# A change to a kernel

A Trainium2 kernel in Tile for eight cores. Each change is traced through the code before it is run; then its result is given, and at the end why.

## The inputs

From the reference program:

~~~python
D_MODEL = 1024
BATCH = 1
SEQ = 1024
DEPTH = 1
HEAD_DIM = 64
ROPE_THETA = 10000.0
EPS = 1e-6
ATTN_SCALE = HEAD_DIM ** -0.5
Q_BLOCK = 128
DSA_HEADS = 8
DSA_Q_RANK = 256
DSA_KV_RANK = 128
IDX_HEADS = 8
IDX_DIM = 64
IDX_SCALE = IDX_HEADS ** -0.5 * IDX_DIM ** -0.5
DSA_TOPK_MAX = 256
NSA_HEADS = 8
NSA_KV_HEADS = 2
NSA_GROUP = NSA_HEADS // NSA_KV_HEADS
CMP_BLOCK = 32
CMP_STRIDE = 16
SLC_BLOCK = 64
SLC_COUNT = 16
WINDOW = 512
FORCE_BONUS = 1e4
MIX_WIDTH = DSA_HEADS * HEAD_DIM + NSA_HEADS * HEAD_DIM
IN_SIZES = (DSA_Q_RANK, DSA_KV_RANK, IDX_DIM, IDX_HEADS,
            NSA_HEADS * HEAD_DIM, 3 * 2 * NSA_KV_HEADS * HEAD_DIM, NSA_HEADS * 3)
IN_WIDTH = sum(IN_SIZES)
MEM_LEN = 256
XATTN_HEADS = 4
XATTN_HEAD_DIM = 128
D_FF = 4 * D_MODEL
kernel_name = "hybrid_dsa_nsa_memory_block"
~~~

The reference program's inputs, by name, type and shape, before any split over the cores:

~~~text
x: bfloat16 [1, 1024, 1024]
mem: bfloat16 [1, 256, 1024]
norm1_g: bfloat16 [1, 1024]
w_in: bfloat16 [1, 1024, 1760]
dsa_cq_g: bfloat16 [1, 256]
dsa_ckv_g: bfloat16 [1, 128]
w_dsa_uq: bfloat16 [1, 256, 512]
w_dsa_ukv: bfloat16 [1, 128, 128]
w_idx_q: bfloat16 [1, 256, 512]
idx_k_ln_g: bfloat16 [1, 64]
idx_k_ln_b: bfloat16 [1, 64]
dsa_qn_g: bfloat16 [1, 64]
dsa_kn_g: bfloat16 [1, 64]
nsa_cmp_pe: bfloat16 [1, 2, 32, 64]
w_nsa_cmp: bfloat16 [1, 2, 32, 64, 64]
nsa_qn_g: bfloat16 [1, 64]
nsa_kn_g: bfloat16 [1, 3, 64]
w_out: bfloat16 [1, 1024, 1024]
norm2_g: bfloat16 [1, 1024]
mem_norm_g: bfloat16 [1, 1024]
w_xq: bfloat16 [1, 1024, 512]
w_xk: bfloat16 [1, 1024, 512]
w_xv: bfloat16 [1, 1024, 512]
xq_norm_g: bfloat16 [1, 128]
xk_norm_g: bfloat16 [1, 128]
w_xo: bfloat16 [1, 512, 1024]
norm3_g: bfloat16 [1, 1024]
w_ff_in: bfloat16 [1, 1024, 4096]
w_ff_out: bfloat16 [1, 4096, 1024]
~~~

## The kernel

This version passes the check below. Parts that the changes do not touch are left out, as marked.

~~~python
import numpy as np
import concourse.bass as bass
import concourse.tile as tile
from concourse import mybir
F32 = mybir.dt.float32
F16 = mybir.dt.float16
BF16 = mybir.dt.bfloat16
ALU = mybir.AluOpType
ACT = mybir.ActivationFunctionType
AX = mybir.AxisListType
NEG = -1.0e30
EPS = 1e-6
NITER = 12
NWARM = 8
ALLC = [list(range(8))]
def input_shard_spec():
    return {
        "mem": (None, "hbm", None),
        "w_xk": (None, None, ("core_a", "core_b")),
        "w_xv": (None, None, ("core_a", "core_b")),
    }
def _bf16(a):
    import ml_dtypes
    return np.ascontiguousarray(a, dtype=np.float32).astype(ml_dtypes.bfloat16)
def _tables():
    inv = (10000.0 ** (-np.arange(32) / 32)).astype(np.float32)
    def cs(pos):
        ang = pos.astype(np.float32)[:, None] * inv[None]
        c, s = np.cos(ang), np.sin(ang)
        return np.concatenate([c, c, -s, s], -1).astype(np.float32)
# ... lines 31 to 58 left out
    shared = np.concatenate([rep.reshape(128, 1024), rept.reshape(128, 1024), np.eye(128, dtype=np.float32), hm], -1)
    sharedf = np.concatenate([np.eye(128, dtype=np.float32), ropec, np.broadcast_to(255.0 - np.arange(9, dtype=np.float32), (128, 9))], -1)
    return rope, _bf16(core), _bf16(shared), sharedf
def kernel(tc, ins, outs):
# ... lines 63 to 70 left out
    V, S, G, T, Y = nc.vector, nc.scalar, nc.gpsimd, nc.tensor, nc.sync
    pid = nc.partition_id()
    x_d, mem_d = ins["x"][0], ins["mem"][0]
    w = {k: ins[k][0] for k in ins if k not in ("x", "mem")}
    S.preload_act_table_set("natural_log_exp_and_others")
    with tc.sbuf_pool(name="pp", bufs=1) as pp, tc.psum_pool(name="ps", bufs=1) as ps:
        cnt = [0]
        def P(shape, dt, name, pool=pp, tag=None, bufs=1):
            cnt[0] += 1
            return pool.tile(shape, dt, name=f"{name}_{cnt[0]}", tag=tag or f"{name}_{cnt[0]}", bufs=bufs)
        def PS(n, dt=F32, tag="a", bufs=2):
            cnt[0] += 1
            return ps.tile([128, n], dt, name=f"ps{tag}_{cnt[0]}", tag=f"ps{tag}", bufs=bufs)
        def row_bc(dst, ap1d, n, eng):
            eng.dma_start(out=dst, in_=ap1d.rearrange("(o n) -> o n", o=1).broadcast_to([128, n]))
        shared = P([128, 2184], BF16, "shared")
        sharedf = P([128, 265], F32, "sharedf")
# ... lines 88 to 99 left out
        MKV = P([128, 8, 256], F16, "MKV")
# ... lines 101 to 103 left out
        def rstd_of(ss, n, dim, pool, name, parts=128, newton=False):
            r = P([128, n], F32, name + "r", pool)
            if not newton:
                S.activation(r[0:parts], ss, ACT.Ln, scale=1.0 / dim, bias=epsc[0:parts])
                S.activation(r[0:parts], r[0:parts], ACT.Exp, scale=-0.5)
                return r
            a = P([128, n], F32, name + "a", pool)
            V.tensor_scalar(a[:], ss, 1.0 / dim, EPS, op0=ALU.mult, op1=ALU.add)
            l = P([128, n], F32, name + "l", pool)
            S.activation(l[:], a[:], ACT.Ln)
            S.activation(r[:], l[:], ACT.Exp, scale=-0.5)
            y2 = P([128, n], F32, name + "y2", pool)
            V.tensor_tensor(y2[:], r[:], r[:], op=ALU.mult)
            V.tensor_tensor(y2[:], y2[:], a[:], op=ALU.mult)
            V.tensor_scalar(y2[:], y2[:], -0.5, 1.5, op0=ALU.mult, op1=ALU.add)
            V.tensor_tensor(r[:], r[:], y2[:], op=ALU.mult)
            return r
        pb_cm = tc.sbuf_pool(name="pb", bufs=1)
        pb = pb_cm.__enter__()
        pa_cm = tc.sbuf_pool(name="pa", bufs=1, side="right")
        ap = pa_cm.__enter__()
        w_in = P([128, 8, 1760], BF16, "w_in", ap, tag="win")
# ... lines 126 to 130 left out
        S.dma_start(out=idb[:], in_=shared_d[:, 2048:2176])
        def w_in_load(a, b):
            Y.dma_start(out=w_in[:, :, a:b], in_=w["w_in"][:, a:b].rearrange("(k p) n -> p k n", p=128))
# ... lines 134 to 145 left out
        def gld(slot, ap1d, n=64):
            row_bc(hg[:, slot:slot + n // 64, :].rearrange("p a b -> p (a b)"), ap1d, n, G)
# ... lines 148 to 167 left out
        m8 = P([128, 4096], BF16, "m8", tag="wxA")
        mem, gm = m8[:, 0:1024], m8[:, 1024:2048]
        wxkv = m8[:, 2048:4096].rearrange("p (k n) -> p k n", k=8)
        dm, wm = core[:, 0:128], core[:, 128:256]
# ... lines 172 to 187 left out
        tpos = P([128, 8, 8, 16], F16, "tpos", pb, tag="tpos")
        hgs = P([128, 2, 64], F32, "hgs", pb)
        K2 = P([128, 2, 1024], F16, "K2", pb)
        Q2 = P([128, 8, 128], F16, "Q2", pb)
        G.memset(Q2[0:64, :, 64:128], 0.0)
        G.memset(Q2[64:128, :, 0:64], 0.0)
        xg32 = P([128, 1024], F32, "xg32", pb, tag="rl", bufs=2)
        xhr = P([128, 1024], BF16, "xhr", ap, tag="r2a")
        xlr = P([128, 1024], BF16, "xlr", ap)
        ss1 = P([128, 1], F32, "ss1", ap)
# ... lines 198 to 201 left out
        def x_tr(i, row, hf):
            xtp[i, hf] = PS(512, BF16, "a")
            for k in range(4):
                kk = 4 * hf + k
                T.transpose(xtp[i, hf][:, k * 128:(k + 1) * 128], row[:, kk * 128:(kk + 1) * 128], idb[:])
            S.copy(xT[i][:, 4 * hf:4 * hf + 4, :].rearrange("p a b -> p (a b)"), xtp[i, hf][:])
        for hf in range(2):
            V.tensor_tensor(xhr[:, halves[hf]], x_sb[:, halves[hf]], g1[:, halves[hf]], op=ALU.mult)
# ... lines 210 to 213 left out
        G.iota(tpos[:], [[128, 8], [1, 8], [8, 16]], base=0, channel_multiplier=0, allow_small_or_imprecise_dtypes=True)
        G.tensor_scalar(hgs[:], hg[:, 6:8, :], 0.125, None, op0=ALU.mult)
        proj = P([128, 1760], F32, "proj", ap)
        chunks = [(0, 456), (968, 1376), (1376, 1760), (456, 968)]
        pj = [PS(512, F32, "p", 4) for _ in range(4)]
        def proj_mm(ci, hls=(0, 1), ks=range(8)):
            a, b = chunks[ci]
            for hl in hls:
                for k in ks:
                    T.matmul(pj[ci][:, 0:b - a], xT[hl][:, k, :], w_in[:, k, a:b], start=(k == 0 and hl == 0), stop=(k == 7 and hl == 1))
        def proj_evac(ci, act):
            a, b = chunks[ci]
            if act:
                S.activation(proj[:, a:b], pj[ci][:, 0:b - a], ACT.Copy, scale=rs1[:, 0:1])
            else:
                V.tensor_scalar(proj[:, a:b], pj[ci][:, 0:b - a], rs1[:, 0:1], None, op0=ALU.mult)
        kvn = proj[:, 968:1736].rearrange("p (b k g d) -> p b k g d", b=3, k=2, g=2)
        def rope_apply(dst, src, n, eng, table, parts=128, tmp=None):
            c2 = table[0:parts, 0:64].unsqueeze(1).broadcast_to([parts, n, 64])
            en = "g" if eng is G else "v"
            t1, t2 = tmp or [P([128, n, 64], F32, f"rp{i}", ap, tag=f"rp{i}{en}_{n}") for i in (1, 2)]
            eng.tensor_tensor(t1[0:parts], src, c2, op=ALU.mult)
            for half in range(2):
                s = table[0:parts, 64 + 32 * half:96 + 32 * half].unsqueeze(1).broadcast_to([parts, n, 32])
                eng.tensor_tensor(t2[0:parts, :, 32 * half:32 * half + 32], src[:, :, 32 - 32 * half:64 - 32 * half], s, op=ALU.mult)
            eng.tensor_tensor(dst, t1[0:parts], t2[0:parts], op=ALU.add)
        khl = P([128, 9, 2, 64], F16, "khl", ap)
        ktl = P([128, 10, 128], F16, "ktl", ap)
        KI = P([128, 8, 128], F16, "KI", ap)
        KR = P([128, 8, 5, 128], F16, "KR", ap)
        VG = P([128, 8, 5, 65], F16, "VG", pb)
        CP = P([128, 8, 256], F32, "CP", tag="wxB")
        KB = P([128, 5, 8, 8, 16], F16, "KB", pb)
        KBv = KB[:].rearrange("p s k r q -> p s (k r q)")
        KIv = P([128, 8, 8, 16], F16, "KIv", pb, tag="KIv")
# ... lines 249 to 264 left out
        for hf in range(2):
            proj_mm(0, (0,), range(4 * hf, 4 * hf + 4))
            x_tr(1, xlr, hf)
            if hf == 0:
                S.activation(sqj[:], x_sb[:], ACT.Square, accum_out=ss1[:])
        rs1 = rstd_of(ss1[:], 1, 1024, ap, "rs1", newton=True)
        proj_mm(0, (1,))
        proj_evac(0, False)
        S.activation(j2[:], proj[:, 0:256], ACT.Square, accum_out=st[:, 0:1])
        S.activation(j3[:], proj[:, 256:384], ACT.Square, accum_out=st[:, 1:2])
        V.tensor_reduce(mu[:], proj[:, 384:448], axis=AX.X, op=ALU.add)
        V.tensor_scalar(mu[:], mu[:], 1.0 / 64, None, op0=ALU.mult)
        V.tensor_scalar(ki[:, 0, :], proj[:, 384:448], mu[:, 0:1], None, op0=ALU.subtract)
        V.tensor_tensor(kis[:], ki[:, 0, :], ki[:, 0, :], op=ALU.mult)
        V.tensor_reduce(kiv_[:], kis[:], axis=AX.X, op=ALU.add)
        V.tensor_scalar(st[:, 1:2], st[:, 1:2], 2.0, None, op0=ALU.mult)
        gwi = proj[:, 448:456]
# ... lines 282 to 284 left out
        G.tensor_scalar(gsg[:], gwi, 0.0, 2.0, op0=ALU.is_ge, op1=ALU.mult)
        G.tensor_scalar(gsg[:], gsg[:], -1.0, None, op0=ALU.add)
        G.tensor_copy(gwb[:], gsg[:])
        G.tensor_tensor(gwa[:], gwi, gsg[:], op=ALU.mult)
# ... lines 289 to 298 left out
        ccl = P([128, 3, 128], F16, "ccl", ap)
        S.copy(cch[:].rearrange("p a b -> p (a b)"), ccp[:, 0:384])
        V.tensor_tensor(ccl[:].rearrange("p a b -> p (a b)"), ccp[:, 0:384], cch[:].rearrange("p a b -> p (a b)"), op=ALU.subtract)
        G.tensor_copy(khl[:, 6:8, 0, :], kvn[:, 0, 0])
# ... lines 303 to 307 left out
        G.tensor_tensor(ki[:, 0, :], ki[:, 0, :], hg[:, 4, :], op=ALU.mult)
        G.tensor_tensor(ki[:, 0, :], ki[:, 0, :], hg[:, 5, :], op=ALU.add)
        qh_, qr_ = [None] * 3, [None] * 3
        qh_[0] = (P([128, 8, 2, 64], F16, "qh0", ap)[:], P([128, 8, 64], F16, "ql0", ap)[:])
        qr_[0] = P([128, 8, 64], F32, "qr0", ap)[:]
        q2 = P([128, 7040], F32, "q2", ap, tag="win")
        qh_[2] = (q2[:, 0:512].bitcast(F16).rearrange("p (h b d) -> p h b d", h=8, b=2), q2[:, 512:768].bitcast(F16).rearrange("p (h d) -> p h d", h=8))
        qr_[2] = q2[:, 1024:1536].rearrange("p (h d) -> p h d", h=8)
        qraw2 = q2[:, 1536:2048].rearrange("p (h d) -> p h d", h=8)
        qsq2 = q2[:, 2048:3072].rearrange("p (j h d) -> p j h d", j=2, h=8)
        qsq1 = P([128, 8, 64], F32, "qsq1", pb, tag="KIv")
        kr = P([128, 5, 64], F32, "kr", ap)[:]
        kh = P([128, 5, 64], F32, "kh", ap)[:]
        khs = kr
        qraw1 = P([128, 8, 64], F32, "qraw1", pb)
        kvs = P([128, 128], F32, "kvs", ap)
        qT = [None, None, None]
        def q_proj(j):
            qp = PS(512, F32, "p", 4)
            n_ = 0
            for t in (cch, ccl):
                for k in range(2):
                    T.matmul(qp[:], t[:, k, :], w_uq[:, k, j * 512:(j + 1) * 512], start=(n_ == 0), stop=(n_ == 3))
                    n_ += 1
            return qp[:].rearrange("p (h d) -> p h d", h=8)
        def q_hilo(j, src, eng, hicopy):
            rope_apply(qr_[j], src, 8, eng, rope)
            hicopy(qh_[j][0], qr_[j].unsqueeze(2).broadcast_to([128, 8, 2, 64]))
            eng.tensor_tensor(qh_[j][1], qr_[j], qh_[j][0][:, :, 0], op=ALU.subtract)
        def q_tr(j, evs, tag="p", nb=4, also=None, hls=(0, 1)):
            pair = qT[j] = qT[j] or []
            for hl in hls:
                tp = PS(1024, F16, tag, nb)
                n_ = 64 if hl else 128
                for h in range(8):
                    T.transpose(tp[0:n_, h * 128:(h + 1) * 128], qh_[j][1][:, h] if hl else qh_[j][0][:, h].rearrange("p a b -> p (a b)"), id16[:])
                if hl == 0 and also:
                    also(tp[:].rearrange("p (h b q) -> p b h q", h=8, b=8))
                dst = P([128, 8, 8, 16], F16, f"qT{j}{hl}", pb, tag=f"qT{j}{hl}")
                evs[hl](dst[0:n_], tp[0:n_].rearrange("p (h b q) -> p b h q", h=8, b=8))
                pair.append(dst[:].rearrange("p b h q -> p b (h q)"))
        qi_ps = q_proj(0)
        kvp = PS(512, F32, "p", 4)
        T.matmul(kvp[:, 0:128], cch[:, 2, :], w_ukv[:], start=True, stop=False)
# ... lines 352 to 361 left out
        for s_ in range(2):
            T.transpose(ktp2[:, s_ * 128:(s_ + 1) * 128], khl[:, 6 + s_].rearrange("p a b -> p (a b)"), id16[:])
            T.transpose(ktp2[0:64, (2 + s_) * 128:(3 + s_) * 128], khl[:, 8, s_], id16[:])
        S.copy(ktl[:, 6:8].rearrange("p a b -> p (a b)"), ktp2[:, 0:256])
        S.copy(ktl[0:64, 8:10].rearrange("p a b -> p (a b)"), ktp2[0:64, 256:512])
        proj_mm(3, (0,))
        V.tensor_tensor(qraw1[:], qi_ps, gwa[:].unsqueeze(2).broadcast_to([128, 8, 64]), op=ALU.mult)
        rope_apply(qr_[0], qraw1[:], 8, V, rope)
        V.tensor_copy(qh_[0][0], qr_[0].unsqueeze(2).broadcast_to([128, 8, 2, 64]))
        V.tensor_tensor(qh_[0][1], qr_[0], qh_[0][0][:, :, 0], op=ALU.subtract)
        V.tensor_tensor(wsel[:], gpw[:, 0:64].rearrange("p (b c) -> p b c", b=8), hm.unsqueeze(1).broadcast_to([128, 8, 8]), op=ALU.mult)
        V.tensor_reduce(wq[:], wsel[:], axis=AX.X, op=ALU.add)
        ktp0 = PS(1024, F16, "a")
        T.transpose(ktp0[:, 0:128], khl[:, 5].rearrange("p a b -> p (a b)"), id16[:])
        S.copy(ktl[:, 5], ktp0[:, 0:128])
        i0 = cg_.remote_dma_broadcast_einops(KI[:], ktl[:, 5, :], remote_sem=s0, repeat="R p f -> S p R f")
        cg_.wait_inc(s0, i0, acquire=[KI[:]])
        for t in (m8[0:1, 0:1], m8[0:1, 1024:1025], m8[0:1, 2048:2049], xg[0:1, 0, 0:1], core[0:1, 0:1], gB[0:1, 0, 0:1]):
            G.memset(t, 0.0)
        Y.dma_start(out=mem, in_=mem_d)
        row_bc(gm, w["mem_norm_g"], 1024, Y)
        Y.dma_start(out=wxkv[:, :, 0:128], in_=w["w_xk"].rearrange("(k p) n -> p k n", p=128))
        Y.dma_start(out=wxkv[:, :, 128:256], in_=w["w_xv"].rearrange("(k p) n -> p k n", p=128))
        row_bc(xg[:, 1, :], w["xk_norm_g"], 128, Y)
        row_bc(xg[:, 0, :], w["xq_norm_g"], 128, Y)
        Y.dma_start(out=core[:], in_=core_d[bass.ds(pid, 1), :, :].rearrange("o p f -> (o p) f"))
        row_bc(gB[:, 0, :], w["norm2_g"], 1024, Y)
        row_bc(gB[:, 1, :], w["norm3_g"], 1024, Y)
        pep = PS(1024, BF16, "a")
        peT = P([64, 8], BF16, "peT", ap)
        T.transpose(pep[0:64, 0:8], pe_r[:], idb[0:8, 0:8])
        S.copy(peT[:], pep[0:64, 0:8])
        S.copy(kvs[:], kvp[:, 0:128])
        kx = kvn[:, 1:3, 0]
        kss = P([128, 5], F32, "kss", ap)
        kh4 = kh[:, 0:4].rearrange("p (a b) d -> p a b d", a=2)
        S.activation(khs[:, 0:4].rearrange("p (a b) d -> p a b d", a=2), kx, ACT.Square)
        S.activation(khs[:, 4], kvs[:, 0:64], ACT.Square)
        q_tr(0, [S.copy, V.tensor_copy], "a", 2)
        cst = PS(512, F32, "p", 4)
        for kv in range(2):
            for j in range(4):
                T.matmul(cst[0:1, kv * 64:(kv + 1) * 64], peT[:, kv * 4 + j:kv * 4 + j + 1], wcmp[0:64, kv, j, :], start=(j == 0), stop=(j == 3))
        csb = P([1, 2, 2, 64], F32, "csb", ap)
        S.copy(csb[:], cst[0:1, 0:128].rearrange("p (k d) -> p k d", k=2).unsqueeze(2).broadcast_to([1, 2, 2, 64]))
        G.tensor_tensor(selw, rept, wq[:].unsqueeze(2).broadcast_to([128, 8, 128]), op=ALU.mult)
        V.tensor_reduce(kss[:], khs, axis=AX.X, op=ALU.add)
        proj_mm(3, (1,))
        V.tensor_copy(KIv[:], KI[:].rearrange("p r (k q) -> p k r q", k=8))
        KIf = KIv[:].rearrange("p k r q -> p (k r q)")
        proj_evac(3, True)
        rk = rstd_of(kss[:], 5, 64, ap, "rk")
        rls = {}
        def ix_qk(bs):
            sp = PS(1024, F32, "a")
            rl = P([128, 2, 1024], F16, "rl", pb, tag="rl", bufs=2)
            o = 0
            for b in bs:
                nk = 128 * (b + 1)
                for c0 in range(0, nk, 512):
                    c1 = min(nk, c0 + 512)
                    st_ = (o + c0) % 512 == 0
                    T.matmul(sp[:, o + c0:o + c1], qT[0][0][:, b, :], KIf[:, c0:c1], start=st_, stop=False, skip_group_check=True)
                    T.matmul(sp[:, o + c0:o + c1], qT[0][1][0:64, b, :], KIf[0:64, c0:c1], start=False, stop=True, skip_group_check=True)
                rls[b] = (rl, o)
                o += nk
            S.activation(rl[:, 0, 0:o], sp[:, 0:o], ACT.Relu)
            return lambda: V.scalar_tensor_tensor(rl[:, 1, 0:o], sp[:, 0:o], 0.0, rl[:, 0, 0:o], op0=ALU.max, op1=ALU.subtract)
        def ix_sum(b):
            nk = 128 * (b + 1)
            rl, o = rls[b]
            for hl in range(2):
                for c0 in range(0, nk, 512):
                    c1 = min(nk, c0 + 512)
                    T.matmul(scp[c0 // 512][:, 0:c1 - c0], selw[:, b, :], rl[:, hl, o + c0:o + c1], start=(b == 7 and hl == 0), stop=(b == c0 // 128 and hl == 1), skip_group_check=True)
        scp = [PS(512, F32, "p", 4) for _ in range(2)]
        lo7 = ix_qk([7])
        qss = P([128, 2, 8], F32, "qss", pb)
        qnv = proj[:, 456:968].rearrange("p (h d) -> p h d", h=8)
        S.activation(qsq2[:, 1], qnv, ACT.Square)
        V.tensor_reduce(qss[:, 1], qsq2[:, 1], axis=AX.X, op=ALU.add)
        lo6 = ix_qk([6])
        cp = PS(512, F32, "p", 4)
        T.matmul(cp[0:63, 0:256], ones1[:, 0:63], csb[:].rearrange("p a b c -> p (a b c)"), start=True, stop=False, skip_group_check=True)
        for kv in range(2):
            for g in range(2):
                for j in range(4):
                    o_ = cp[0:63, kv * 128 + g * 64:kv * 128 + g * 64 + 64]
                    if kv == 0:
                        T.matmul(o_, ktl[:, 6 + g, j:j + 125:2], wcmp[:, 0, j, :], start=False, stop=(j == 3), skip_group_check=True)
                    else:
                        T.matmul(o_, ktl[0:64, 8 + g, j:j + 125:2], wcmp[0:64, 1, j, :], start=False, stop=(j == 3), skip_group_check=True)
        G.tensor_copy(vrow[:, 0:2, 0:64], kvn[:, 1, 1])
        G.tensor_copy(vrow[:, 2:4, 0:64], kvn[:, 2, 1])
        G.tensor_copy(vrow[:, 4, 0:64], kvs[:, 64:128])
        i2 = cg_.remote_dma_broadcast_einops(VG[:].rearrange("p k a b -> p k (a b)"), vrow[:].rearrange("p a b -> p (a b)"), remote_sem=s2, repeat="R (kb ii) f -> S (R ii) kb f", sizes=dict(ii=16))
        V.tensor_tensor(kh4, kx, rk[:, 0:4].rearrange("p (a b) -> p a b", a=2).unsqueeze(3).broadcast_to([128, 2, 2, 64]), op=ALU.mult)
        V.scalar_tensor_tensor(kh[:, 4], kvs[:, 0:64], rk[:, 4:5], hg[:, 3, :], op0=ALU.mult, op1=ALU.mult)
        V.tensor_tensor(kh4, kh4, hg[:, 1:3, :].unsqueeze(2).broadcast_to([128, 2, 2, 64]), op=ALU.mult)
        rq2 = rstd_of(qss[:, 1], 8, 64, ap, "rq2")
        lo7()
        G.tensor_tensor(qraw2, qnv, rq2[:].unsqueeze(2).broadcast_to([128, 8, 64]), op=ALU.mult)
        G.tensor_tensor(qraw2, qraw2, hgs[:, 1:2, :].broadcast_to([128, 8, 64]), op=ALU.mult)
        cpm = P([128, 256], F32, "cpm", ap, tag="cpm")
        S.copy(cpm[0:63], cp[0:63, 0:256])
        i3 = cg_.remote_dma_broadcast_einops(CP[0:63], cpm[0:63], remote_sem=s3, repeat="R p f -> S p R f")
        rope_apply(qr_[2], qraw2, 8, G, rope, tmp=[q2[:, c:c + 512].rearrange("p (h d) -> p h d", h=8) for c in (3072, 3584)])
        lo6()
        rope_apply(kr, kh, 5, V, rope)
        V.tensor_copy(khl[:, 0:5, 0, :], kr)
        V.tensor_tensor(khl[:, 0:5, 1, :], kr, khl[:, 0:5, 0, :], op=ALU.subtract)
        lo5 = ix_qk([5])
        ix_sum(7)
        ktp = PS(1024, F16, "a")
        for s_ in range(5):
            T.transpose(ktp[:, s_ * 128:(s_ + 1) * 128], khl[:, s_].rearrange("p a b -> p (a b)"), id16[:])
        S.copy(ktl[:, 0:5].rearrange("p a b -> p (a b)"), ktp[:, 0:640])
        i1 = cg_.remote_dma_broadcast_einops(KR[:].rearrange("p r a b -> p r (a b)"), ktl[:, 0:5, :].rearrange("p a b -> p (a b)"), remote_sem=s1, repeat="R p f -> S p R f")
        G.tensor_copy(qh_[2][0], qr_[2].unsqueeze(2).broadcast_to([128, 8, 2, 64]))
        G.tensor_tensor(qh_[2][1], qr_[2], qh_[2][0][:, :, 0], op=ALU.subtract)
        ix_sum(6)
        lo5()
        lo4 = ix_qk([4])
        ix_sum(5)
        lo4()
        mrow = P([128, 1024], F16, "mrow", ap, tag="r2a")
        G.tensor_tensor(mrow[:], mem, gm, op=ALU.mult)
        cg_.wait_inc(s2, i2, acquire=[VG[:]])
        cg_.wait_inc(s3, i3, acquire=[CP[0:63]])
        cg_.wait_inc(s1, i1, acquire=[KR[:]])
        for s_ in range(2, 5):
            G.tensor_copy(KB[:, s_], KR[:, :, s_, :].rearrange("p r (k q) -> p k r q", k=8))
        ix_qk3 = ix_qk([3])
        ix_sum(4)
        ix_qk3()
        lo2 = ix_qk([2, 0, 1])
        lo2()
        ix_sum(3)
        sc = P([128, 1024], F32, "sc", pb)
        am2 = P([128, 2], F32, "am2", pb)
        def sc_half(c):
            V.tensor_tensor(sc[:, c * 512:(c + 1) * 512], scp[c][:], fmm[:, c * 512:(c + 1) * 512], op=ALU.add)
            V.tensor_reduce(am2[:, c:c + 1], scp[c][:], axis=AX.X, op=ALU.max, apply_absolute_value=True)
        sc_half(1)
        def q2_copy(t):
            for g in range(2):
                S.copy(Q2[64 * g:64 * g + 64].rearrange("p b (h q) -> p b h q", h=8)[:, :, 4 * g:4 * g + 4], t[64 * g:64 * g + 64, :, 4 * g:4 * g + 4])
        q_tr(2, [S.copy, S.copy], also=q2_copy)
        ix_sum(2)
        ix_sum(1)
        ix_sum(0)
        mss = P([128, 1], F32, "mss", ap)
        mj = P([128, 1024], BF16, "mj", ap, tag="junk")
        S.activation(mj[:], mem, ACT.Square, accum_out=mss[:])
        rm = rstd_of(mss[:], 1, 1024, pb, "rm")
        V.tensor_scalar(ge[:], proj[:, 1736:1760], -1.0, 80.0, op0=ALU.mult, op1=ALU.min)
        S.activation(ge[:], ge[:], ACT.Exp)
        V.tensor_scalar(ge[:], ge[:], 1.0, None, op0=ALU.add)
        V.reciprocal(gw[:], ge[:])
        gw16 = P([128, 24], F16, "gw16", ap)
        V.tensor_copy(gw16[:], gw[:])
        for s_ in range(2):
            V.tensor_copy(KB[:, s_], KR[:, :, s_, :].rearrange("p r (k q) -> p k r q", k=8))
        sc_half(0)
        for g in range(2):
            Y.dma_start(out=K2[64 * g:64 * g + 64, 0], in_=KBv[0:64, g])
        def lob(kind, b):
            return max(0, b - 4) if kind == "win" else 0
        negms = {k: P([128, 8], F16, f"negm_{k}", pb) for k in ("slc", "win", "dsa", "cmp")}
        KS = {"slc": [0, 1], "win": [2, 3], "dsa": [4]}
        qd_ps = q_proj(1)
        S.copy(qraw1[:], qd_ps)
        S.activation(qsq1[:], qraw1[:], ACT.Square)
        gp = PS(256, F32, "p", 4)
        for b in range(8):
            T.matmul(gp[:, b * 24:(b + 1) * 24], rep[:, b, :], gw16[:], start=True, stop=True)
        gps = P([128, 8, 24], F32, "gps", pb)
        S.copy(gps[:].rearrange("p a b -> p (a b)"), gp[:, 0:192])
        for g in range(2):
            Y.dma_start(out=K2[64 * g:64 * g + 64, 1], in_=KBv[0:64, 2 + g])
        mT = P([128, 8, 128], F16, "mT", pb, tag="qT00")
        mp = PS(1024, F16, "p", 4)
        for k in range(8):
            T.transpose(mp[:, k * 128:(k + 1) * 128], mrow[:, k * 128:(k + 1) * 128], id16[:])
        cgm.__exit__(None, None, None)
        pa_cm.__exit__(None, None, None)
        w1_cm = tc.sbuf_pool(name="w1p", bufs=1, side="right", reuse_waits="tile")
        w1p = w1_cm.__enter__()
        W1 = [P([128, 4096], BF16, f"W1{k}", w1p) for k in range(6)]
        KLd = P([128, 4, 1024], F16, "KLd", w1p, tag="W16")
        KL4 = P([128, 4, 1024], F16, "KL4", w1p, tag="W17")
        pc_cm = tc.sbuf_pool(name="pc", bufs=1, reuse_waits="tile")
        ap = pc_cm.__enter__()
        Y.dma_start(out=KL4[64:65].rearrange("p a b -> p (a b)"), in_=ones_d[:, 0:4096])
        Y.dma_start(out=KLd[96:97].rearrange("p a b -> p (a b)"), in_=ones_d[:, 0:4096])
        KL = [KL4[0:65, i] for i in range(4)]
        Y.dma_start(out=KL4[0:64, 0:2], in_=KBv[0:64, 0:2])
        Y.dma_start(out=KL4[0:64, 2:4], in_=KBv[0:64, 2:4])
        wxq = P([128, 8, 512], BF16, "wxq", pp, tag="wxA")
        wod = P([128, 4, 1024], BF16, "wod", ap)
        won = P([128, 4, 1024], BF16, "won", pp, tag="wxB")
        Y.dma_start(out=won[:], in_=w["w_out"][512:1024, :].rearrange("(k p) n -> p k n", p=128))
        Y.dma_start(out=wod[:], in_=w["w_out"][0:512, :].rearrange("(k p) n -> p k n", p=128))
        Y.dma_start(out=wxq[:], in_=w["w_xq"].rearrange("(k p) n -> p k n", p=128))
        for bp in range(4):
            Y.dma_start(out=KLd[0:64, bp], in_=KBv[0:64, 4])
        for k in range(4):
            Y.dma_start(out=W1[k][:], in_=w["w_ff_in"][k * 128:(k + 1) * 128, :])
        amax = P([128, 1], F32, "amax", pb)
        psc = P([128, 1], F32, "psc", pb)
        inv = P([128, 1], F32, "inv", pb)
        V.tensor_scalar(amax[:], am2[:, 0:1], am2[:, 1:2], 1e-30, op0=ALU.max, op1=ALU.max)
        V.tensor_scalar(psc[:], amax[:], 1.001, None, op0=ALU.mult)
        V.reciprocal(inv[:], psc[:])
        s16 = P([128, 1024], F16, "s16", pb)
        V.tensor_scalar(s16[:], sc[:], inv[:, 0:1], -4.0, op0=ALU.mult, op1=ALU.max)
        V.tensor_scalar(psc[:], amax[:], -(2.0 ** -36), None, op0=ALU.mult)
        kcr = CP[0:63, 0, 0:128].rearrange("p (g d) -> p g d", g=2)
# ... lines 580 to 595 left out
        def search(it, fill=None):
            half = 2.0 ** -(it + 1)
            cn = cns[:, it:it + 1]
            sg = P([128, 1], F32, "sg", pb, tag="sg")
            V.tensor_scalar(junk, s16[:], mid[:, 0:1], 0.0, op0=ALU.is_ge, op1=ALU.add, accum_out=cn)
            if fill:
                fill()
            V.tensor_scalar(sg[:], cn, 255.5, 0.5, op0=ALU.is_ge, op1=ALU.subtract)
            V.scalar_tensor_tensor(mid[:], sg[:], 2.0 * half, mid[:], op0=ALU.mult, op1=ALU.add)
        def max_pass(kind, b):
            l0 = 128 * lob(kind, b)
            nk = 128 * (b + 1) - l0
            sp = PS(1024, F32, "a")
            for c0 in range(0, nk, 512):
                c1 = min(nk, c0 + 512)
                st_ = True
                if kind == "dsa":
                    T.matmul(sp[:, c0:c1], QM[0:96, b, :], KLd[0:96, b // 2, c0:c1], start=True, stop=True, skip_group_check=True)
                    continue
                if kind == "win" and b >= 4 and c0 == 0:
                    T.matmul(sp[:, 0:128], idb[:], wm, start=True, stop=False, skip_group_check=True)
                    st_ = False
                if c1 == nk:
                    T.matmul(sp[:, nk - 128:nk], idb[:], dm, start=st_, stop=False, skip_group_check=True)
                    st_ = False
                T.matmul(sp[:, c0:c1], Q2[:, b, :], K2[:, int(kind == "win"), l0 + c0:l0 + c1], start=st_, stop=True, skip_group_check=True)
            return lambda: V.tensor_reduce(negms[kind][:, b:b + 1], sp[:, 0:nk], axis=AX.X, op=ALU.max, negate=True)
        def row_pass(kind, bs):
            q = qT[1] if kind == "dsa" else qT[2]
            c0 = 128 * (bs[0] % 4)
            p0 = 96 if kind == "dsa" else 64
            n = 128 * len(bs)
            mr = PS(512, F32, "p", 4) if kind == "cmp" else mrow_ps
            for j, b in enumerate(bs):
                T.matmul(mr[p0:p0 + 1, c0 + 128 * j:c0 + 128 * j + 128], negms[kind][:, b:b + 1], id16[:], start=True, stop=True, skip_group_check=True)
            S.copy(q[1][p0:p0 + 1, bs[0]:bs[0] + len(bs), :].rearrange("p b n -> p (b n)"), mr[p0:p0 + 1, c0:c0 + n])
        def keep_warm(n_):
            for _ in range(n_):
                T.matmul(mrow_ps[0:1, :], onesb[:, 0:1], fmm[:, 0:512], start=True, stop=True, skip_group_check=True)
        def st_tiles(kind, bp):
            bs = (2 * bp, 2 * bp + 1)
            pairs, singles = [], []
            for kb in range(lob(kind, bs[0]), bs[1] + 1):
                v = [b for b in bs if lob(kind, b) <= kb <= b]
                (pairs if len(v) == 2 else singles).append((kb, v))
            tiles, cur, n = [], [], 0
            for kb, v in pairs + singles:
# ... lines 643 to 649 left out
        def st_pass(kind, tile_):
            dsa = kind == "dsa"
            q = qT[1] if dsa else qT[2]
            ks = KS[kind]
            gw_ = 128 // len(ks)
            tp = PS(512, F32, "p", 4)
            tpv = tp[:].rearrange("p (s n) -> p s n", s=4)
            pt = P([128, 4, 128], F16, "pt", ap, tag="pt", bufs=10)
            for kb, v, s0_ in tile_:
                nv = len(v)
# ... lines 660 to 664 left out
                for jv, b in enumerate(v):
                    if not dsa and kb == b:
                        T.matmul(tpv[:, s0_ + jv, :], dm, idb[:], start=False, stop=True, skip_group_check=True)
                    elif kind == "win" and kb == b - 4:
                        T.matmul(tpv[:, s0_ + jv, :], wm, idb[:], start=False, stop=True, skip_group_check=True)
                    PTs[kind, b, kb] = (pt, s0_ + jv)
            def finish():
                for kb, v, s0_ in tile_:
                    nv = len(v)
                    if dsa:
                        T.matmul(tpv[:, s0_:s0_ + nv, :], KLd[0:97, v[0] // 2, 128 * kb:128 * kb + 128], q[1][0:97, v[0]:v[0] + nv, :], start=False, stop=True, skip_group_check=True)
                        continue
                    for gi, kslot in enumerate(ks):
                        T.matmul(tpv[:, s0_:s0_ + nv, gw_ * gi:gw_ * (gi + 1)], KL[kslot][:, 128 * kb:128 * kb + 128], q[1][0:65, v[0]:v[0] + nv, gw_ * gi:gw_ * (gi + 1)],
                                 start=False, stop=True, skip_group_check=True)
                n = tile_[-1][2] + len(tile_[-1][1])
                S.activation(pt[:, 0:n, :].rearrange("p b n -> p (b n)"), tp[:, 0:n * 128], ACT.Exp)
            return finish
        def pv_pass(kind, b):
            ks = KS[kind]
            gw_ = 128 // len(ks)
            l0 = lob(kind, b)
            if (kind, b // 4) not in pvp:
                pvp[kind, b // 4] = PS(512, F32, "p", 4)
            pv = pvp[kind, b // 4]
# ... lines 690 to 696 left out
        def pv_keep(kind, hb, pv):
            if kind not in pvs:
                pvs[kind] = P([128, 8, 65], F32, f"pvs_{kind}", pb)
            S.copy(pvs[kind][:, hb * 4:hb * 4 + 4, :].rearrange("p b c -> p (b c)"), pv[:, 0:260])
        def mem_kv():
            mkp = PS(512, F32, "p", 4)
            for k in range(8):
                T.matmul(mkp[:, 0:256], mT[:, k, :], wxkv[:, k, :], start=(k == 0), stop=(k == 7))
            S.activation(mkj[:], mkp[:, 0:128], ACT.Square, scale=rm[:, 0:1], accum_out=mks[:])
            S.activation(mkv[:, 128:256], mkp[:, 128:256], ACT.Copy, scale=rm[:, 0:1])
            S.activation(mkk[:], mkp[:, 0:128], ACT.Copy, scale=rm[:, 0:1])
            rmk = rstd_of(mks[:], 1, 128, ap, "rmk")
            return lambda: V.scalar_tensor_tensor(mkn2[:], mkk[:], rmk[:, 0:1], xgm[:], op0=ALU.mult, op1=ALU.mult)
        def mem_send():
            mkt = PS(1024, F16, "p", 4)
            T.transpose(mkt[:, 0:128], mkn2[:], id16[:])
            S.copy(mkv[:, 0:128], mkt[:, 0:128])
            with tc.collective(replica_groups=ALLC, shared_outs=[MKV[:]], sems=1) as cm_:
                (s4,) = cm_.sems
                i4 = cm_.remote_dma_broadcast_einops(MKV[:], mkv[:], remote_sem=s4, repeat="R p f -> S p R f")
                cm_.wait_inc(s4, i4, acquire=[MKV[:]])
# ... lines 718 to 724 left out
        mkn2 = P([128, 128], F16, "mkn2", ap)
        sct = P([128, 1024], F32, "sct", pb, tag="rl", bufs=2)
        def pool_a():
            G.tensor_tensor(CP[0:63, 0:4], CP[0:63, 0:4], CP[0:63, 4:8], op=ALU.add)
            G.tensor_tensor(CP[0:63, 0:2], CP[0:63, 0:2], CP[0:63, 2:4], op=ALU.add)
            G.tensor_tensor(CP[0:63, 0], CP[0:63, 0], CP[0:63, 1], op=ALU.add)
            G.tensor_copy(vc[0:63, :, 0:64], CP[0:63, 0, 128:256].rearrange("p (g d) -> p g d", g=2))
        def pool_a2():
            for g in range(2):
                S.activation(kcs[0:63, g], kcr[:, g], ACT.Square, accum_out=kc2[0:63, g:g + 1])
            rkc = rstd_of(kc2[0:63], 2, 64, ap, "rkc", parts=63)
            G.tensor_tensor(kcn[0:63], kcr, rkc[0:63].unsqueeze(2).broadcast_to([63, 2, 64]), op=ALU.mult)
            G.tensor_tensor(kcn[0:63], kcn[0:63], hg[0:63, 0:1, :].broadcast_to([63, 2, 64]), op=ALU.mult)
            rope_apply(kcq[0:63], kcn[0:63], 2, G, ropec, parts=63)
            G.tensor_copy(kch[0:63, :, 0, :], kcq[0:63])
            G.tensor_tensor(kch[0:63, :, 1, :], kcq[0:63], kch[0:63, :, 0, :], op=ALU.subtract)
# ... lines 741 to 743 left out
        def pool_b():
            rq1 = rstd_of(qss[:, 0], 8, 64, pb, "rq1")
            G.tensor_tensor(qraw1[:], qraw1[:], rq1[:].unsqueeze(2).broadcast_to([128, 8, 64]), op=ALU.mult)
            G.tensor_tensor(qraw1[:], qraw1[:], hgs[:, 0:1, :].broadcast_to([128, 8, 64]), op=ALU.mult)
            rope_apply(qr_[1], qraw1[:], 8, G, rope)
            G.tensor_copy(qh_[1][0], qr_[1].unsqueeze(2).broadcast_to([128, 8, 2, 64]))
            G.tensor_tensor(qh_[1][1], qr_[1], qh_[1][0][:, :, 0], op=ALU.subtract)
        def pool_c():
            G.tensor_scalar(sct[:], tpos[:].rearrange("p a b c -> p (a b c)"), psc[:, 0:1], None, op0=ALU.mult)
            G.tensor_tensor(sct[:], sct[:], sc[:], op=ALU.add)
        def cmp_t():
            kcp = PS(1024, F16, "a")
            for g in range(2):
                T.transpose(kcp[:, g * 64:g * 64 + 63], kch[0:63, g].rearrange("p a b -> p (a b)"), id16[0:63, 0:63])
                S.copy(kcT[:, g, :], kcp[:, g * 64:g * 64 + 63])
                S.copy(kcL[0:64, g, :], kcp[0:64, g * 64:g * 64 + 63])
        def cmp_max():
            cs_ = PS(512, F32, "p", 4)
            csv = cs_[:, 0:504].rearrange("p (b n) -> p b n", b=8)
            T.matmul(cs_[:, 0:504], idb[:], core[:, 256:760], start=True, stop=False, skip_group_check=True)
            for b in range(8):
                for g in range(2):
                    T.matmul(csv[64 * g:64 * g + 64, b, :], qn[0][:, b, 64 * g:64 * g + 64], kcT[:, g, :], start=False, stop=True, skip_group_check=True)
            def red():
                cm32 = P([128, 8], F32, "cm32", ap)
                V.tensor_reduce(cm32[:], csv, axis=AX.X, op=ALU.max, negate=True)
                V.tensor_scalar(negms["cmp"][:], cm32[:], 60000.0, None, op0=ALU.min)
            return red
        def cmp_dg():
            row_pass("cmp", (0, 1, 2, 3))
            row_pass("cmp", (4, 5, 6, 7))
        PTc = P([128, 8, 128], F16, "PTc", pb, tag="qT01")
        def cmp_st():
            ctp = PS(1024, F32, "a")
            for b in range(8):
                o_ = ctp[0:63, b * 128:(b + 1) * 128]
                T.matmul(o_, core[:, 256 + 63 * b:256 + 63 * b + 63], idb[:], start=(b % 4 == 0), stop=False, skip_group_check=True)
            cv = ctp[0:63, :].rearrange("p (b n) -> p b n", b=8)
            for b0 in (0, 4):
                for g in range(2):
                    for hl in range(2):
                        T.matmul(cv[:, b0:b0 + 4, 64 * g:64 * g + 64], kcL[:, g, :] if hl else kcT[:, g, :], qn[hl][0:65 if hl else 128, b0:b0 + 4, 64 * g:64 * g + 64], start=False, stop=(hl == 1 and g == 1), skip_group_check=True)
            S.activation(PTc[0:63].rearrange("p a b -> p (a b)"), ctp[0:63, :], ACT.Exp)
        def cmp_pv():
            for hb in range(2):
                pv = PS(512, F32, "p", 4)
                for b in range(4 * hb, 4 * hb + 4):
                    for g in range(2):
                        T.matmul(pv[64 * g:64 * g + 64, (b % 4) * 65:(b % 4) * 65 + 65], PTc[0:63, b, 64 * g:64 * g + 64], vc[0:63, g, :], start=True, stop=True)
                pv_keep("cmp", hb, pv)
# ... lines 794 to 800 left out
        half = 2.0 ** -NITER
        y = P([128, 1024], F32, "y", pb, tag="rl", bufs=2)
        def fin0():
            V.tensor_scalar(hi[:], mid[:], half, None, op0=ALU.add)
            V.scalar_tensor_tensor(chs[:], cns[:], 255.5, cns[:], op0=ALU.is_lt, op1=ALU.mult)
            V.tensor_scalar(los[:], mid[:], -half - 2.0 ** -10, 1.001, op0=ALU.add, op1=ALU.mult)
            V.tensor_scalar(junk, s16[:], hi[:, 0:1], -60000.0, op0=ALU.is_ge, op1=ALU.mult)
            V.tensor_reduce(ch[:], chs[:], axis=AX.X, op=ALU.max)
            V.tensor_tensor(los[:], los[:], amax[:], op=ALU.mult)
        def fin1():
            V.scalar_tensor_tensor(y[:], junk, 1.0e25, sct[:], op0=ALU.mult, op1=ALU.add)
            V.tensor_scalar(ch[:], ch[:], 247.0, None, op0=ALU.max)
        def fin2():
            V.max(y9[:, 0:8], y[:])
            V.tensor_scalar(y9[:], y9[:], los[:, 0:1], None, op0=ALU.max)
            V.scalar_tensor_tensor(y9[:], ix9, ch[:, 0:1], y9[:], op0=ALU.is_equal, op1=ALU.mult)
            V.tensor_reduce(thr[:], y9[:], axis=AX.X, op=ALU.add)
            V.tensor_scalar(junk, sct[:], thr[:, 0:1], -60000.0, op0=ALU.is_lt, op1=ALU.mult)
            for bp in (3, 2, 1, 0):
                Y.dma_start(out=KLd[64:96, bp, 0:256 * bp + 256], in_=junk[32 * bp:32 * bp + 32, 0:256 * bp + 256])
            for k in (4, 5):
                V.memset(W1[k][0:1, 0:1], 0.0)
                Y.dma_start(out=W1[k][:], in_=w["w_ff_in"][k * 128:(k + 1) * 128, :])
# ... lines 824 to 828 left out
        def o_tr(O, oT, b0, b1, cp):
            op_ = PS(512, F32, "p", 4)
            for b in range(b0, b1):
                for par in range(2):
                    T.matmul(op_[64 * par:64 * par + 64, (b - b0) * 64:(b - b0 + 1) * 64], O[:, b, :], id2[:, par], start=True, stop=True, skip_group_check=True)
            cp(oT[:, :, b0:b1, :], op_[:, 0:64 * (b1 - b0)].rearrange("p (b k i) -> p k b i", b=b1 - b0, k=4))
        def o_proj(oT, wo, last, nhs=(0, 1)):
            for nh in nhs:
                for k in range(4):
                    T.matmul(xpa[nh][:], oT[:, k].rearrange("p b i -> p (b i)"), wo[:, k, nh * 512:(nh + 1) * 512], start=False, stop=(last and k == 3), skip_group_check=True)
        def dsa_fin(hb):
            rec = P([128, 8], F32, "rec", ap, tag="rec", bufs=3)
            pvv = pvp["dsa", hb][:, 0:260].rearrange("p (b c) -> p b c", b=4)
            rs_ = slice(hb * 4, hb * 4 + 4)
            V.tensor_scalar(rec[:, rs_], pvv[:, :, 64], 1e-30, None, op0=ALU.max)
            V.reciprocal(rec[:, rs_], rec[:, rs_])
            V.tensor_tensor(Od[:, rs_, :], pvv[:, :, 0:64], rec[:, rs_].unsqueeze(2).broadcast_to([128, 4, 64]), op=ALU.mult)
        on = P([128, 8, 64], F32, "on", pb)
        gate = P([128, 8, 3], F32, "gate", pb)
        gsel = P([128, 8, 3, 8], F32, "gsel", ap)
        def gates():
            for b3 in range(3):
                G.tensor_tensor(gsel[:, :, b3, :], gps[:, :, b3:24:3], hm.unsqueeze(1).broadcast_to([128, 8, 8]), op=ALU.mult)
        def nsa_fin(br, kind):
            rec = P([128, 8], F32, "rec", ap, tag="rec", bufs=3)
            V.tensor_scalar(rec[:], pvs[kind][:, :, 64], 1e-30, None, op0=ALU.max)
            V.reciprocal(rec[:], rec[:])
            V.tensor_tensor(rec[:], rec[:], gate[:, :, br], op=ALU.mult)
            rb = rec[:].unsqueeze(2).broadcast_to([128, 8, 64])
            if br == 0:
                G.tensor_tensor(on[:], pvs[kind][:, :, 0:64], rb, op=ALU.mult)
            else:
                ont = P([128, 8, 64], F32, "ont", ap, tag="rp1g_8")
                G.tensor_tensor(ont[:], pvs[kind][:, :, 0:64], rb, op=ALU.mult)
                G.tensor_tensor(on[:] if br == 1 else On[:], on[:], ont[:], op=ALU.add)
        S.copy(mT[:].rearrange("p a b -> p (a b)"), mp[:])
        pool_a()
        dve = [lambda f, it=it: search(it, f) for it in range(NITER)]
        for f_ in (fin0, fin1, fin2):
            dve.append(lambda f, f_=f_: (f_(), f and f()))
        def tick(f=None, n_=1):
            for _ in range(n_):
                if dve:
                    dve.pop(0)(f)
                    f = None
            if f:
                f()
        def stream(pairs, hook, hook2):
            n_ = len(pairs)
            for i in range(n_ + 2):
                A = pairs[i] if i < n_ else None
                B = pairs[i - 1] if 1 <= i <= n_ else None
                C = pairs[i - 2] if i >= 2 else None
                bt = [] if B is None else ["cmp"] if B[0] == "cmp" else [(B[0], t) for t in st_tiles(*B)]
                def st_two():
                    fs = []
                    while bt and len(fs) < 2:
                        t = bt.pop(0)
                        fs.append(cmp_st if t == "cmp" else st_pass(*t))
                    for f in fs:
                        f()
# ... lines 890 to 893 left out
                elif A:
                    tick(max_pass(A[0], 2 * A[1] + 1), 2 if i == 3 else 1)
                if B:
                    if B[0] == "cmp":
                        cmp_dg()
                    else:
                        row_pass(B[0], (2 * B[1], 2 * B[1] + 1))
                if i == 0:
# ... lines 902 to 916 left out
        QM = None
# ... lines 918 to 936 left out
        def hook2(i):
            nonlocal xpa, QM
            if i == 5:
                QM = P([128, 8, 128], F16, "QM", pb, tag="qT00")
# ... lines 941 to 967 left out
        pb_cm.__exit__(None, None, None)
        with tc.sbuf_pool(name="mp", bufs=1, reuse_waits="tile") as mp_:
            W2 = P([128, 32, 1024], BF16, "W2", mp_)
            for k in range(4):
                Y.dma_start(out=W2[:, k * 8:(k + 1) * 8, :], in_=w["w_ff_out"][k * 1024:(k + 1) * 1024, :].rearrange("(a p) n -> p a n", p=128))
            def gain_T(src, gslot, name):
                hrow = P([128, 1024], F16, name + "h", mp_, tag="nh")
                hT = P([128, 8, 128], F16, name + "T", mp_)
                for nh in range(2):
                    V.tensor_tensor(hrow[:, nh * 512:(nh + 1) * 512], src[nh][:], gB[:, gslot, nh * 512:(nh + 1) * 512], op=ALU.mult)
                    tp = PS(512, F16, "p", 4)
                    for k in range(4):
                        kk_ = nh * 4 + k
                        T.transpose(tp[:, k * 128:(k + 1) * 128], hrow[:, kk_ * 128:(kk_ + 1) * 128], id16[:])
                    S.copy(hT[:, nh * 4:nh * 4 + 4, :].rearrange("p a b -> p (a b)"), tp[:])
                return hT
            def sumsq(src, name):
                j = P([128, 1024], BF16, name + "j", mp_, tag="nj")
                s_ = P([128, 2], F32, name + "s", mp_)
                for nh in range(2):
                    S.activation(j[:, nh * 512:(nh + 1) * 512], src[nh][:], ACT.Square, accum_out=s_[:, nh:nh + 1])
                return s_
# ... lines 990 to 1088 left out
~~~

## The check

Each version is built for the chip and then run in the instruction-level simulator with its race detector on. The run must end, and the outputs must be finite and agree with the reference within bounds. A version can fail by a data race, a semaphore race, a deadlock, NaN or inf, wrong values, a read of memory that it has not written, or a refusal by the build. The simulator fills memory that was never written with NaN and refuses most reads of bytes that still belong to an earlier tile. Tile gives a tile its slot at its first write; tiles of one tag take their slots in the order in which the code first writes them, while other ready work may be reordered; a deadlock over slots is found when the kernel is built.

## Change 1, to the kernel above

~~~diff
--- before.py
+++ after.py
@@ -412,9 +412,10 @@
         proj_evac(3, True)
         rk = rstd_of(kss[:], 5, 64, ap, "rk")
         rls = {}
-        def ix_qk(bs):
-            sp = PS(1024, F32, "a")
-            rl = P([128, 2, 1024], F16, "rl", pb, tag="rl", bufs=2)
+        def ix_qk(bs, rl=None):
+            sp = PS(512, F32, "p", 4) if rl is not None else PS(1024, F32, "a")
+            if rl is None:
+                rl = P([128, 2, 1024], F16, "rl", pb, tag="rl", bufs=2)
             o = 0
             for b in bs:
                 nk = 128 * (b + 1)
@@ -436,11 +437,11 @@
                     T.matmul(scp[c0 // 512][:, 0:c1 - c0], selw[:, b, :], rl[:, hl, o + c0:o + c1], start=(b == 7 and hl == 0), stop=(b == c0 // 128 and hl == 1), skip_group_check=True)
         scp = [PS(512, F32, "p", 4) for _ in range(2)]
         lo7 = ix_qk([7])
+        lo6 = ix_qk([6])
         qss = P([128, 2, 8], F32, "qss", pb)
         qnv = proj[:, 456:968].rearrange("p (h d) -> p h d", h=8)
         S.activation(qsq2[:, 1], qnv, ACT.Square)
-        V.tensor_reduce(qss[:, 1], qsq2[:, 1], axis=AX.X, op=ALU.add)
-        lo6 = ix_qk([6])
+        lo3 = ix_qk([3], q2[:, 4096:4608].bitcast(F16).rearrange("p (t n) -> p t n", t=2))
         cp = PS(512, F32, "p", 4)
         T.matmul(cp[0:63, 0:256], ones1[:, 0:63], csb[:].rearrange("p a b c -> p (a b c)"), start=True, stop=False, skip_group_check=True)
         for kv in range(2):
@@ -455,23 +456,31 @@
         G.tensor_copy(vrow[:, 2:4, 0:64], kvn[:, 2, 1])
         G.tensor_copy(vrow[:, 4, 0:64], kvs[:, 64:128])
         i2 = cg_.remote_dma_broadcast_einops(VG[:].rearrange("p k a b -> p k (a b)"), vrow[:].rearrange("p a b -> p (a b)"), remote_sem=s2, repeat="R (kb ii) f -> S (R ii) kb f", sizes=dict(ii=16))
+        mrow = P([128, 1024], F16, "mrow", ap, tag="r2a")
+        G.tensor_tensor(mrow[:], mem, gm, op=ALU.mult)
         V.tensor_tensor(kh4, kx, rk[:, 0:4].rearrange("p (a b) -> p a b", a=2).unsqueeze(3).broadcast_to([128, 2, 2, 64]), op=ALU.mult)
         V.scalar_tensor_tensor(kh[:, 4], kvs[:, 0:64], rk[:, 4:5], hg[:, 3, :], op0=ALU.mult, op1=ALU.mult)
         V.tensor_tensor(kh4, kh4, hg[:, 1:3, :].unsqueeze(2).broadcast_to([128, 2, 2, 64]), op=ALU.mult)
+        lo7()
+        V.tensor_reduce(qss[:, 1], qsq2[:, 1], axis=AX.X, op=ALU.add)
         rq2 = rstd_of(qss[:, 1], 8, 64, ap, "rq2")
-        lo7()
-        G.tensor_tensor(qraw2, qnv, rq2[:].unsqueeze(2).broadcast_to([128, 8, 64]), op=ALU.mult)
-        G.tensor_tensor(qraw2, qraw2, hgs[:, 1:2, :].broadcast_to([128, 8, 64]), op=ALU.mult)
         cpm = P([128, 256], F32, "cpm", ap, tag="cpm")
         S.copy(cpm[0:63], cp[0:63, 0:256])
         i3 = cg_.remote_dma_broadcast_einops(CP[0:63], cpm[0:63], remote_sem=s3, repeat="R p f -> S p R f")
+        G.tensor_tensor(qraw2, qnv, rq2[:].unsqueeze(2).broadcast_to([128, 8, 64]), op=ALU.mult)
+        G.tensor_tensor(qraw2, qraw2, hgs[:, 1:2, :].broadcast_to([128, 8, 64]), op=ALU.mult)
         rope_apply(qr_[2], qraw2, 8, G, rope, tmp=[q2[:, c:c + 512].rearrange("p (h d) -> p h d", h=8) for c in (3072, 3584)])
         lo6()
+        lo3()
         rope_apply(kr, kh, 5, V, rope)
         V.tensor_copy(khl[:, 0:5, 0, :], kr)
         V.tensor_tensor(khl[:, 0:5, 1, :], kr, khl[:, 0:5, 0, :], op=ALU.subtract)
+        ix_sum(7)
+        qd_ps = q_proj(1)
+        S.copy(qraw1[:], qd_ps)
+        S.activation(qsq1[:], qraw1[:], ACT.Square)
         lo5 = ix_qk([5])
-        ix_sum(7)
+        ix_sum(6)
         ktp = PS(1024, F16, "a")
         for s_ in range(5):
             T.transpose(ktp[:, s_ * 128:(s_ + 1) * 128], khl[:, s_].rearrange("p a b -> p (a b)"), id16[:])
@@ -479,24 +488,19 @@
         i1 = cg_.remote_dma_broadcast_einops(KR[:].rearrange("p r a b -> p r (a b)"), ktl[:, 0:5, :].rearrange("p a b -> p (a b)"), remote_sem=s1, repeat="R p f -> S p R f")
         G.tensor_copy(qh_[2][0], qr_[2].unsqueeze(2).broadcast_to([128, 8, 2, 64]))
         G.tensor_tensor(qh_[2][1], qr_[2], qh_[2][0][:, :, 0], op=ALU.subtract)
-        ix_sum(6)
+        ix_sum(3)
         lo5()
         lo4 = ix_qk([4])
         ix_sum(5)
         lo4()
-        mrow = P([128, 1024], F16, "mrow", ap, tag="r2a")
-        G.tensor_tensor(mrow[:], mem, gm, op=ALU.mult)
         cg_.wait_inc(s2, i2, acquire=[VG[:]])
         cg_.wait_inc(s3, i3, acquire=[CP[0:63]])
         cg_.wait_inc(s1, i1, acquire=[KR[:]])
         for s_ in range(2, 5):
             G.tensor_copy(KB[:, s_], KR[:, :, s_, :].rearrange("p r (k q) -> p k r q", k=8))
-        ix_qk3 = ix_qk([3])
-        ix_sum(4)
-        ix_qk3()
         lo2 = ix_qk([2, 0, 1])
         lo2()
-        ix_sum(3)
+        ix_sum(4)
         sc = P([128, 1024], F32, "sc", pb)
         am2 = P([128, 2], F32, "am2", pb)
         def sc_half(c):
@@ -529,9 +533,6 @@
             return max(0, b - 4) if kind == "win" else 0
         negms = {k: P([128, 8], F16, f"negm_{k}", pb) for k in ("slc", "win", "dsa", "cmp")}
         KS = {"slc": [0, 1], "win": [2, 3], "dsa": [4]}
-        qd_ps = q_proj(1)
-        S.copy(qraw1[:], qd_ps)
-        S.activation(qsq1[:], qraw1[:], ACT.Square)
         gp = PS(256, F32, "p", 4)
         for b in range(8):
             T.matmul(gp[:, b * 24:(b + 1) * 24], rep[:, b, :], gw16[:], start=True, stop=True)
~~~

### Trace

1. Hunks in order.
 - `ix_qk(bs, rl=None)`: a given `rl` selects a one-bank tag "p" tile, otherwise tag "a" (two banks) plus an "rl" slot.
 - `lo6` moves up, and `lo3 = ix_qk([3], q2[:, 4096:4608]...)` is added before `cp`.
 - `mrow` (tag "r2a") moves ahead on GpSimd; the `qss[:, 1]` reduce moves after `lo7()`; the `qraw2` multiplies move after send i3.
 - `lo3()` is added; `ix_sum(7)` and `q_proj(1)` with `qraw1`/`qsq1` come before `lo5`; `ix_sum` order becomes 7,6,3,5,4,2,1,0.
 - The old block-3 lines, the later `mrow` and the later `q_proj(1)` lines go.

2. Shape of the new `rl`. 512 F32 columns bitcast to F16 give 1024, split t=2, n=512. For b=3, nk=512, one trip c0=0, c1=512, `st_` true, o=0; relu writes `rl[:, 0, 0:512]`, lo3 writes `rl[:, 1, 0:512]`. `sp` is 512 F32, one 2 KiB bank. VectorE reads one PSUM tensor and one SBUF tensor, which the Trainium skill's PSUM page allows.

3. Does 4096:4608 of `q2` collide? Printed uses are 0:768, 1024:2048, 2048:3072, 3072:4096, so the range is free in the printed lines. `q2` takes the "win" slot from `w_in`, whose last printed reader, `proj_mm(3, (1,))`, is already issued. Both are 28160 bytes per partition.

4. Tag "p", four slots. First writes run: `cst`, lo3's `sp`, `cp`, `scp[0]`, `scp[1]` (both at `ix_sum(7)`), then `qd_ps`. With lo3, cp, scp0, scp1 in place, `qd_ps` needs one back. lo3's bank is freed by relu and `lo3()`, cp's by `S.copy(cpm[0:63], ...)`; neither needs `qd_ps`. `S.copy(qraw1[:], qd_ps)` frees that one, and `q_tr(2)` then finds two slots beside the scp pair.

5. Tags "a" and "rl". "a": sp7, sp6, sp5, ktp, sp4, sp2; sp5 waits for `lo7()`, ktp for `lo6()`, sp4 for `lo5()` or the ktl copy. "rl": rl7, rl6, rl5, rl4, rl2. rl5 needs `ix_sum(7)`, rl4 needs `ix_sum(6)`, rl2 needs `ix_sum(5)`; each reader stands ahead of its writer now.

6. Sum order. `scp[0]` starts at b=7 and stops at b=0. b=3 covers 0:512, so moving it before 5 and 4 only reorders additions. `scp[1]` takes 7,6,5,4, stop at `b == c0 // 128` = 4, and `sc_half(1)` follows `ix_sum(4)`. Every `rls[b]` is set before its sum, and its low half too: `lo3()` precedes `ix_sum(3)`, `lo4()` precedes `ix_sum(4)`.

7. Does `qsq1` clash? It has `tag="KIv"`, bufs 1, shared with `KIv`. The new `S.activation(qsq1[:], qraw1[:], ACT.Square)` is written before `ix_qk([5])`, `[4]` and `[2, 0, 1]`, which still read `KIf`. So `qsq1` gets no slot until the last of these matmuls is done; no bytes are overwritten, since the slot is given at first write after release. Is that a cycle?

8. If ScalarE had to keep code order, relu 5 would sit behind `qsq1`, sp5 and ktp would hold both "a" slots, and sp4 would never start. But other ready work may be reordered past a write that waits for a slot. Following the needs: `qsq1` ← matmuls of [2,0,1] ← "a" slots ← relu 5 and 4, `S.copy(ktl...)`, lo5, lo4 ← `ix_sum` 7, 6. None reads `qsq1`; `qd_ps` is freed by the copy to `qraw1`, not by the square. The tag order KIv then qsq1 holds, and no edge returns. This delays the square instead of closing a loop.

9. Moved work. `V.tensor_reduce(qss[:, 1]...)` still precedes `rq2`. `mrow` reads `mem` and `gm`, whose Y loads are issued earlier after the G memsets; the printed `xhr` reads that release r2a come before. `qraw1`'s earlier reader, `rope_apply(qr_[0], qraw1[:], ...)`, precedes its rewrite. `q_proj(1)` reads `cch`, `ccl`, `w_uq` as `q_proj(0)` did; the `w_uq` load is among left-out lines.

10. Sends and waits: i2, i3, i1 keep their order and semaphores, and each still precedes its `wait_inc`. The i3 send moves ahead of `qraw2` only; `cpm` is written just above it.

11. Forecast: the riskiest access is `qsq1` on the KIv slot, closed by the absence of any `qsq1` reader among the lines that free `KIv`, given that ready ScalarE work may go past it. A slot deadlock at build is the main remaining risk; otherwise the version should pass.

Verdict before the run: it passes the check (chance of passing: 66 in 100).

### Result

The version deadlocked.

~~~text
concourse.bass_interp.DeadlockException: Deadlock detected!
Tile won_165_752 (needed by I-753, InstDMACopy from kernel.py::564) is waiting for a slot of tag 'wxB' of pool 'pp' (bufs=1); all of that tag's slots are held by CP_50_228.
Tile wxq_163_750 (needed by I-755, InstDMACopy from kernel.py::566) is waiting for a slot of tag 'wxA' of pool 'pp' (bufs=1); all of that tag's slots are held by m8_22_164.
Tile qsq1_90_378 (needed by I-595, InstActivation from kernel.py::481) is waiting for a slot of tag 'KIv' of pool 'pb' (bufs=1); all of that tag's slots are held by KIv_52_230.
Tile psa_133_620 (needed by I-622, InstMatmult from kernel.py::425) is waiting for a slot of tag 'psa' of pool 'ps' (bufs=2); all of that tag's slots are held by psa_130_596, psa_132_607.
If the tiles on a line above must be live at the same time, raise bufs= for their tag or give some of them another tag.
Core 0, ins I-602, InstActivation from kernel.py::429 deadlocked waiting for instruction I-595, InstActivation from kernel.py::481 to start in instruction I-602
Core 0, ins I-613, InstTensorCopy from kernel.py::487 deadlocked waiting for instruction I-602, InstActivation from kernel.py::429 to start in instruction I-613
Core 0, ins I-614, InstRemoteDMABroadcastHostgenTriggerAnt from kernel.py::488 deadlocked waiting for instruction I-613, InstTensorCopy from kernel.py::487 to complete in instruction I-614
Core 0, ins I-615, InstTensorCopy from kernel.py::489 deadlocked waiting for instruction I-614, InstRemoteDMABroadcastHostgenTriggerAnt from kernel.py::488 to start in instruction I-615
Core 0, ins I-616, InstTensorTensor from kernel.py::490 deadlocked waiting for instruction I-615, InstTensorCopy from kernel.py::489 to complete in instruction I-616
Core 0, ins I-619, InstTensorScalarPtr from kernel.py::430 deadlocked waiting for instruction I-602, InstActivation from kernel.py::429 to complete in instruction I-619
[cut]
~~~

## Trying a fix

`qsq1_90_378` waits at I-595, the square on line 481, for the only `KIv` slot, held by `KIv_52_230`. That slot is free only after every `KIf` read, the last in `ix_qk([2, 0, 1])`. The change wrote the square before `ix_qk([5])`. Relu 5 (I-602) waits for I-595 to start, and `S.copy(ktl...)` (I-613) waits for I-602. So sp5 (`psa_130_596`) and `ktp` (`psa_132_607`) keep both "a" slots, sp4 (`psa_133_620`) waits, and the remaining `KIf` reads never come. Step 8 drew this cycle but let relu 5 pass the square. The `won` and `wxq` waits look downstream; the message is cut. One repair is to write the square after those reads. Its old place does this without more SBUF; `q_proj(1)` and the `qraw1` copy stay early.

~~~diff
--- before.py
+++ after.py
@@ -479,5 +479,4 @@
         qd_ps = q_proj(1)
         S.copy(qraw1[:], qd_ps)
-        S.activation(qsq1[:], qraw1[:], ACT.Square)
         lo5 = ix_qk([5])
         ix_sum(6)
@@ -534,4 +533,5 @@
         negms = {k: P([128, 8], F16, f"negm_{k}", pb) for k in ("slc", "win", "dsa", "cmp")}
         KS = {"slc": [0, 1], "win": [2, 3], "dsa": [4]}
+        S.activation(qsq1[:], qraw1[:], ACT.Square)
         gp = PS(256, F32, "p", 4)
         for b in range(8):
~~~

With the square below `ix_qk([2, 0, 1])`, no ScalarE line ahead of a `KIf` read needs the `KIv` slot. In code order sp5, `ktp`, sp4 and sp2 each find an "a" slot already released by earlier lines, and the "rl" tiles likewise. `qraw1` has its own tag and nothing printed rewrites it before the square. No tile or byte is added. The remaining risk is a hidden fault, chiefly a left-out user of `q2[:, 4096:4608]`. Chance of passing: 86 in 100.

The patched version passed the check.

The run confirms that writing the square after the last `KIf` reads removes the deadlock; the patched version was not run on a chip. It cures the fault at its source and adds no wait. It gives up only the early square: `q_proj(1)`, the `qraw1` copy and the rest of the change stay. A place straight after `lo2()` would also follow those reads. A separate tag for `qsq1` is another cure, if `pb` has room.

## Why change 1 failed

A tag with `bufs=1` holds one tile (code), and a ScalarE instruction written behind one that waits for a slot can be held there (message). Here relu 5 (I-602) had to wait for I-595 to start, so it could not get past.

Before the change the square followed all `ix_qk` calls and their ScalarE work. When it asked for the `KIv` slot, nothing that frees the slot was left behind it.

On a chip. The build stops while the instructions are being ordered, so no program exists and nothing reaches a chip.

The trace in hindsight. Step 8 went wrong. It named the exact loop under "If ScalarE had to keep code order", then dismissed it with "other ready work may be reordered past a write that waits for a slot" and "no edge returns". Asking who reads `qsq1` followed data edges only; the edge that returns is the place in ScalarE's queue.

The printed code was enough to show the danger: `tag="KIv"` with one slot, the square written before `lo5 = ix_qk([5])`, and two "a" slots for block 5, `ktp` and block 4.

Step 7's facts hold. Step 5 counted the "a" slots correctly ("sp4 for `lo5()` or the ktl copy") but did not note that both stand behind the square. Step 11 then offered the same unproved reordering as the closing argument, though it did name a slot deadlock as the main risk. The "p" order in step 4 and the 28160 bytes in step 3 stand on recount. Step 9 speaks of "the printed `xhr` reads", but the printed lines only write `xhr`; its reads are likely among the left-out lines. That plays no part in this deadlock.

To carry over. When an instruction is moved ahead of the last readers of a tile whose slot it must wait for, check whether those readers depend, through data or through slots in SBUF or PSUM, on work written behind it on the same engine. Where that later work has to wait for the moved instruction to start, as I-602 did for I-595, a slot wait holds it, and overtaking does not break the cycle.
